# A change to a kernel

A Trainium2 kernel in Tile. Each change is traced through the code before it is run; then its result is given, and at the end why.

## The inputs

From the reference program:

~~~python
D_MODEL = 1024
BATCH = 1
SEQ = 256
DEPTH = 2
GRID_W = 64
CTX_LEN = 256
N_BRANCH = 4
BRANCH_W = 256
ML_HEADS = 4
ML_DH = 64
ML_CHUNK = 128
CONV_W = 3
DA_HEADS = 4
DA_DK = 32
DA_DV = 64
Q_BLOCK = 128
ROPE_BASE = 10000.0
FN_GROUPS = 4
FN_GD = 64
SG_GROUPS = 4
SG_GD = 64
SG_CHUNK = 128
D_FF = 2816
EPS = 1e-6
COL_SIZES = (2 * ML_HEADS * ML_DH, ML_HEADS * ML_DH, ML_HEADS * ML_DH, 4 * ML_HEADS,
             2 * DA_HEADS * DA_DK, 2 * DA_HEADS * DA_DK, DA_HEADS * DA_DV,
             FN_GROUPS * FN_GD, SG_GROUPS * SG_GD, SG_GROUPS * SG_GD, N_BRANCH * D_MODEL)
IN_WIDTH = sum(COL_SIZES)
kernel_name = 'hybrid_mlstm_diffattn_fnet_sgu_dit_trunk'
_first_inputs = setup_inputs
_narrow_inputs = setup_inputs
~~~

The reference program's inputs, by name, type and shape:

~~~text
x: float32 [1, 256, 1024]
c: float32 [1, 1024]
ctx: float32 [1, 256, 1024]
c_ctx: float32 [1024]
w_ada: float32 [2, 1024, 6144]
b_ada: float32 [2, 6144]
norm_g: float32 [2, 4, 1024]
w_in: float32 [2, 1024, 6672]
ml_conv_w: float32 [2, 3, 512]
ml_conv_b: float32 [2, 512]
ml_gate_b: float32 [2, 2, 2, 4]
ml_norm: float32 [2, 256]
da_lam: float32 [2, 4, 32]
da_subln: float32 [2, 64]
sg_norm: float32 [2, 256]
sg_w: float32 [2, 4, 128, 128]
sg_b: float32 [2, 4, 128]
w_branch: float32 [2, 4, 256, 1024]
w_out: float32 [2, 1024, 1024]
ffn_up: float32 [2, 1024, 5632]
ffn_conv_w: float32 [2, 3, 2816]
ffn_conv_b: float32 [2, 2816]
ffn_down: float32 [2, 2816, 1024]
~~~

## The kernel

This version passes the check below. Parts that the changes do not touch are left out, as marked.

~~~python
import math
from contextlib import ExitStack, contextmanager
import numpy as np
import concourse.bass as bass
import concourse.tile as tile
from concourse import mybir
from concourse._compat import with_exitstack
F32 = mybir.dt.float32
F32R = mybir.dt.float32r
I32 = mybir.dt.int32
AF = mybir.ActivationFunctionType
ALU = mybir.AluOpType
AX = mybir.AxisListType
PSUM = bass.MemoryType.PSUM
D = 1024
KD = 8
T = 512
FF = 2816
# ... lines 19 to 25 stand in the diff
V_G, V_BA, V_MW, V_MB, V_FW, V_FB, V_GB, V_END = 0, 32, 80, 92, 96, 162, 184, 185
B_ML, B_SG, B_SUB, B_LAM, B_END = 0, 256, 512, 576, 704
@with_exitstack
def trunk_kernel(ctx: ExitStack, tc: tile.TileContext, I, out):
    nc = tc.nc
    per = ctx.enter_context(tc.tile_pool(name="per", bufs=1))
    vp = ctx.enter_context(tc.tile_pool(name="vp", bufs=2))
    lp = ctx.enter_context(tc.tile_pool(name="lp", bufs=1))
    rawp = ctx.enter_context(tc.tile_pool(name="rawp", bufs=CFG["raw"]))
    hip = ctx.enter_context(tc.tile_pool(name="hip", bufs=CFG["hi"]))
    lop = ctx.enter_context(tc.tile_pool(name="lop", bufs=CFG["hi"]))
    hp = ctx.enter_context(tc.tile_pool(name="hp", bufs=1))
    tiny = ctx.enter_context(tc.tile_pool(name="tiny", bufs=4))
    wk = ctx.enter_context(tc.tile_pool(name="wk", bufs=2))
    mmp = ctx.enter_context(tc.tile_pool(name="mmp", bufs=CFG["mm"], space=PSUM))
    axp = ctx.enter_context(tc.tile_pool(name="axp", bufs=8 - CFG["mm"], space=PSUM))
    drp = ctx.enter_context(tc.tile_pool(name="drp", bufs=2, space=bass.MemoryType.DRAM))
    cst = per.tile([128, C_END], F32, name="cst")
    idr = per.tile([128, 36], F32R, name="idr")
    ident = cst[:, C_ID:C_ID + 128]
    onec = cst[:, C_ONE:C_ONE + 1]
    def aux(name="aux"):
        return axp.tile([128, 512], F32, tag="aux", name=name)
    def mmb(name="mm"):
        return mmp.tile([128, 512], F32, tag="mm", name=name)
    turn = [0.0, CFG["tb"]]
    todo = []
    sq = []
# ... lines 54 to 58 left out
    def open_ada(stack, side, ns):
        pool = stack.enter_context(tc.tile_pool(name="adap", bufs=1, side=side))
# ... lines 61 to 63 left out
    def init_ada(ad):
# ... lines 65 to 67 left out
        e = pool.tile([128, 1024], F32, name="ar", tag="ar", bufs=2)
        for st in range(ns):
            nc.scalar.activation(out=e, in_=scb[:, st, :], func=AF.Tanh, scale=0.5)
            nc.vector.scalar_tensor_tensor(out=scb[:, st, :], in0=e, scalar=1.0, in1=scb[:, st, :],
                                           op0=ALU.add, op1=ALU.mult)
    def tick(n=1, after=None):
        for _ in range(n):
            if todo:
                if after is None:
                    todo.pop(0)()
                else:
                    with tc.issue_after(after):
                        todo.pop(0)()
    def wload(src, n=1024):
        raw = rawp.tile([128, 1024], F32, tag="raw", name="raw")
        nc.sync.dma_start(out=raw[:, :n], in_=src)
        wn[0] += 1
        hpool, lpool = (hip, lop)
        if more and more_on and wn[0] % (CFG["hi"] + CFG["x1"]) >= CFG["hi"]:
            hpool, lpool = more
        hi = hpool.tile([128, 1024], F32R, tag="hi", name="hi")
        lo = lpool.tile([128, 1024], F32R, tag="lo", name="lo")
        with after(hold[0]):
            nc.scalar.copy(hi[:, :n], raw[:, :n])
# ... lines 92 to 96 left out
        e.tensor_tensor(out=lo[:, :n], in0=raw[:, :n], in1=hi[:, :n].bitcast(F32), op=ALU.subtract)
        return hi, lo
    def mm3(ps, a, b, start, stop):
        nc.tensor.matmul(ps, a[0], b[0], start=start, stop=False)
        nc.tensor.matmul(ps, a[0], b[1], start=False, stop=False)
        nc.tensor.matmul(ps, a[1], b[0], start=False, stop=stop)
    def gemm(ps, wt, act, c0, c1, ks=range(KD), w0=0, first=True, last=True):
        n = len(ks)
        for i, k in enumerate(ks):
            s = slice((w0 + i) * 128, (w0 + i + 1) * 128)
            mm3(ps, (wt[0][:, s], wt[1][:, s]), (act[k][0][:, c0:c1], act[k][1][:, c0:c1]),
                first and i == 0, last and i == n - 1)
# ... lines 109 to 111 left out
    def rsqrt(v, n, post=1.0):
        y = tiny.tile([128, 16], F32, tag="rs_y", name="rs_y")
# ... lines 114 to 136 left out
    def rstd_rows(st, n, spread=True):
        nt = n // 128
# ... lines 139 to 151 left out
        P["bv"] = lp.tile([128, B_END], F32, tag="bv", name="bv")
# ... lines 153 to 155 left out
    def ada_main(n, sct, pool):
        ps = aux("ada")
        for kh in range(2):
            raw = pool.tile([128, 1024], F32, tag="ada_w", name="ada_w", bufs=CFG["nst"])
            nc.sync.dma_start(out=raw, in_=I["w_ada"][n, kh])
            for j in range(4):
                at = nc.tensor.matmul(ps[32 * j:32 * j + 32, 0:256], sct[:, kh * 4 + j, :],
# ... lines 163 to 167 left out
    def ada_fin(n, sb, mod, vec):
        p2 = aux("ada2")
        for i in range(2):
            at = nc.tensor.matmul(p2[:, 2 * i:2 * i + 2], sb[:, i * 128:(i + 1) * 128], cst[:, C_SEL:C_SEL + 2],
# ... lines 172 to 177 left out
    def ada_row(ad, i, m, ns, mod, vec):
        pool, scb, junk = ad
        raw = pool.tile([128, 1024], F32, tag="ar", name="ar", bufs=2)
        nc.sync.dma_start(out=raw, in_=I["w_adaT"][i])
        for st in range(ns):
# ... lines 183 to 200 left out
    class Stat:
        def __init__(self, n, plan):
            self.n, self.plan, self.st, self.acc = n, plan, None, None
        def flush(self, last):
            first = self.st is None
# ... lines 206 to 211 left out
            t = wk.tile([128, 512], F32, tag="sq" if lone or p[k] != "n" else "acc", name="sq", bufs=2)
# ... lines 213 to 247 left out
        def take(self, m, ps, c0, c1, add=False, stat=False, i=0):
# ... lines 249 to 279 left out
    def x_to_tokens(pool):
        for t in range(2):
            xt.append(pool.tile([128, D], F32, name=f"xt{t}"))
# ... lines 283 to 288 left out
    def row_of(G, tag, scale):
        pt = aux("row")
# ... lines 291 to 311 left out
    class TokOut:
# ... lines 313 to 315 left out
        def mm(self, t, d, a, w, first, last):
# ... lines 317 to 321 left out
            jk = wk.tile([128, 512], F32, tag="sq", name="jk")
            nc.scalar.activation(out=jk, in_=self.acc[t][d], func=AF.Square, accum_out=self.ss[t][:, d:d + 1])
            y = wk.tile([128, 512], F32, tag="acc", name="yt")
# ... lines 325 to 350 left out
            jk = wk.tile([128, 512], F32, tag="sq", name="jk")
# ... lines 352 to 373 left out
    def start(stp):
# ... lines 375 to 387 left out
        ps = [mmb("f0"), mmb("f1")]
# ... lines 389 to 416 left out
        def shifted(i):
            ks = slice(2 * i, 2 * i + 2)
            nc.vector.tensor_copy(Bh[:, ks, :], mod[:, ks, :])
            nc.vector.tensor_tensor(out=Bl[:, ks, :], in0=mod[:, ks, :], in1=Bh[:, ks, :].bitcast(F32), op=ALU.subtract)
            for k in (2 * i, 2 * i + 1):
                for c0 in (0, 256):
                    s = c0 // 256
                    xk = x0[k][:, c0:c0 + 256]
                    nc.scalar.activation(out=h[k][0][:, c0:c0 + 256], in_=xk, func=AF.Identity, bias=mod[:, k, s:s + 1],
                                         scale=1.0)
# ... lines 427 to 445 left out
        nb = CFG["nb"]
        for j in range(7):
# ... lines 448 to 456 left out
            if j >= 3:
                if j >= 7 - nb:
                    bmain(j - 7 + nb)
                proj(j - 3)
        def bstep(i):
            bmain(nb + i)
            if i + nb <= 5:
                for q in range(4) if i + nb == 5 else []:
                    bproj(q)
            if i + nb == 5:
                bs = wk.tile([128, 512], F32, tag="t2", name="bs")[:, 0:256]
                nc.vector.tensor_scalar(out=bs[0:2, :], in0=pb[0][0:2, 0:256], scalar1=256.0, scalar2=None, op0=ALU.mult)
                pt = aux("bwt")
                for c in range(2):
                    nc.tensor.transpose(pt[:, 2 * c:2 * c + 2], bs[0:2, c * 128:(c + 1) * 128], ident[0:2, 0:2])
                nc.vector.tensor_copy(bw, pt[:, 0:4].rearrange("p (c s) -> p c s", c=2))
        return h, (ps, bstep, bw)
    def layer(l):
        last = l == 1
        Pl = P[l]
        vec, bv = Pl["vec"], Pl["bv"]
        load_layer2(l, Pl)
        lam_init = 0.8 - 0.6 * math.exp(-0.3 * l)
        TQ = 256 if last else 512
        NTQ = TQ // 128
        mod = mods[l]
        ns = 1 if last else 2
        i0 = 32 if last else -16
        if l == 1:
# ... lines 486 to 488 left out
            xtp = ctx.enter_context(tc.tile_pool(name="xtp", bufs=1, side="right"))
            for nm in ("hi2", "lo2"):
                more.append(ctx.enter_context(tc.tile_pool(name=nm, bufs=CFG["x1"], side="right")))
        with ExitStack() as es:
            es1 = ExitStack()
            zap = es.enter_context(tc.tile_pool(name="zap", bufs=1))
            es4 = ExitStack()
            if l == 0:
                h, pre = start(es4.enter_context(tc.tile_pool(name="stp", bufs=1)))
            brp = es1.enter_context(tc.tile_pool(name="brp", bufs=3, side="right"))
            za = [zap.tile([128, TQ], F32, name=f"za{m}", tag=f"za{m}") for m in range(KD)]
            z = []
            br = {}
            def new_br(g):
                br[g] = [(brp.tile([128, TQ], F32R, name=f"bh{k}", tag=f"bh{k}"),
                          brp.tile([128, TQ], F32R, name=f"bl{k}", tag=f"bl{k}")) for k in range(2)]
            def split_out(dst, src, scale=None):
                if scale is None:
                    nc.scalar.copy(dst[0], src)
                    nc.vector.tensor_tensor(out=dst[1], in0=src, in1=dst[0].bitcast(F32), op=ALU.subtract)
                else:
                    nc.scalar.activation(out=dst[0], in_=src, func=AF.Copy, scale=scale)
                    nc.vector.scalar_tensor_tensor(out=dst[1], in0=src, scalar=scale, in1=dst[0].bitcast(F32),
                                                   op0=ALU.mult, op1=ALU.subtract)
            def hot():
                return later(-CFG["hot"] if last else 0)
            def tm_proj(i, nt, take, wt=None):
                wt = wt or [wload(I["w_tm"][l, i, kh]) for kh in range(2)]
                for t2 in range(0, nt, 2):
                    ps = mmb()
                    for t in range(2):
                        c = (t2 + t) * 128
                        for k in range(KD):
                            w = wt[k // 4]
                            s = slice((k % 4) * 256, (k % 4 + 1) * 256)
                            mm3(ps[:, t * 256:(t + 1) * 256], (h[k][0][:, c:c + 128], h[k][1][:, c:c + 128]),
                                (w[0][:, s], w[1][:, s]), k == 0, k == KD - 1)
                    take(t2, ps.rearrange("p (t c) -> p t c", t=2))
            def finish_heads(g, hs, t2, wmul, wbc, post):
                sq = wk.tile([128, 512], F32, tag="t1", name="fsq")
                hv = hs[:, t2:t2 + 2, :].rearrange("p t (h d) -> p (t h) d", d=64)
                sv = sq.rearrange("p (a d) -> p a d", d=64)
                if CFG["fa"]:
                    nc.scalar.activation(out=sq.rearrange("p (t c) -> p t c", t=2), in_=hs[:, t2:t2 + 2, :], func=AF.Square)
                else:
                    nc.gpsimd.tensor_tensor(out=sv, in0=hv, in1=hv, op=ALU.mult)
                v = tiny.tile([128, 16], F32, tag="rs_v", name="rs_v")[:, :8]
                nc.vector.tensor_reduce(out=v, in_=sv, axis=AX.X, op=ALU.add)
                nc.vector.tensor_scalar(out=v, in0=v, scalar1=1.0 / 64, scalar2=EPS, op0=ALU.mult, op1=ALU.add)
                r = rsqrt(v, 8, post)
                nc.vector.tensor_tensor(out=sv, in0=hv, in1=r.rearrange("p (a o) -> p a o", o=1).to_broadcast([128, 8, 64]),
                                        op=ALU.mult)
                (nc.vector if CFG["fd"] else nc.gpsimd).tensor_tensor(out=wbc(sq), in0=wbc(sq), in1=wmul, op=ALU.mult)
                for k in range(2):
                    pt = aux("pt")
                    for t in range(2):
                        nc.tensor.transpose(pt[:, t * 128:(t + 1) * 128],
# ... lines 546 to 559 stand in the diff
                    gemm(ps[:, :TQ], wb, br[g], 0, TQ, ks=range(2), w0=2 * (m % 4))
                    o = za[m] if first else sig
                    at = nc.vector.scalar_tensor_tensor(out=o, in0=sig, scalar=1.0, in1=ps[:, :TQ], op0=ALU.add,
                                                        op1=ALU.mult)
                    if not first:
# ... lines 565 to 571 stand in the diff
                new_br(2)
                ft = w2.tile([128, 4, 256], F32, name="ft")
                dft = w2.tile([128, F_END], F32, name="dft")
                nc.sync.dma_start(out=dft, in_=I["dft"])
                def take_f(t2, ps):
                    with hot():
                        nc.scalar.copy(ft[:, t2:t2 + 2, :], ps)
                if pre is None:
                    fps = [mmb("f0")]
                    wt = [wload(I["w_tm"][l, 4, kh]) for kh in range(2)]
                    for k in range(KD):
                        for t in range(NTQ):
                            tm_k(fps[0], h, wt[k // 4], t, k)
                else:
                    fps, bstep, bw = pre
                    bstep(0)
                for i, ps in enumerate(fps):
                    take_f(2 * i, ps.rearrange("p (t c) -> p t c", t=2))
                ns_ = NTQ // 2
                PQ = []
                for k in range(2):
                    pq = w2.tile([128, ns_, 256], F32, name=f"PQ{k}")
                    ps = aux("f1").rearrange("p (s c) -> p s c", s=2)
                    for s in range(ns_):
# ... lines 596 to 598 left out
                        if pre is not None:
                            bstep(1 + 2 * k + s)
                    with hot():
                        nc.scalar.copy(pq, ps[:, 0:ns_, :])
                    PQ.append(pq)
                if pre is not None:
                    bstep(5)
                for k in range(2):
                    pq = PQ[k]
                    if pre is not None:
                        nc.vector.tensor_tensor(out=pq[:, :, 0:1], in0=pq[:, :, 0:1],
                                                in1=bw[:, k, :].rearrange("p (s o) -> p s o", o=1), op=ALU.add)
                    pl, pu = aux("f2"), aux("f3")
# ... lines 612 to 619 left out
                    with hot():
# ... lines 621 to 624 left out
            def mlstm():
                es2 = ExitStack()
                w2 = es2.enter_context(tc.tile_pool(name="w2", bufs=1, side="right"))
                new_br(0)
                Bt = w2.tile([128, T], F32, name="mlB", tag="mlB")
                NM = w2.tile([128, T], F32, name="mlNM")
                uem = w2.tile([128, 2, 4, 64], F32, name="uem")
                nc.gpsimd.memset(Bt, 0.0)
                nc.gpsimd.memset(NM, 0.0)
                Gt = w2.tile([128, 4, 2, 2, 32], F32, name="Gt", tag="mlU")
                nc.gpsimd.memset(Gt, 0.0)
                v1 = w2.tile([128, 4, 4, 65], F32, name="v1")
                nc.gpsimd.memset(v1[:, :, :, 64:65], 1.0)
                wt = [wload(I["w_v"][l, :, 816 * i:min(816 * i + 816, 2176)], min(816, 2176 - 816 * i)) for i in range(3)]
                for t in range(4):
                    ps = mmb("v")
                    c = t * 128
                    for k in range(KD):
                        w = wt[k // 3]
                        s = slice((k % 3) * 272, (k % 3 + 1) * 272)
                        mm3(ps[:, 0:272], (h[k][0][:, c:c + 128], h[k][1][:, c:c + 128]), (w[0][:, s], w[1][:, s]),
                            k == 0, k == KD - 1)
                    nc.vector.tensor_copy(Gt[:, t, :, :, 0:4], ps[:, 256:272].rearrange("p (a b c) -> p a b c", a=2, b=2))
                    nc.scalar.copy(v1[:, t, :, 0:64], ps[:, 0:256].rearrange("p (h d) -> p h d", d=64))
                ps = aux("pg")
                for t in range(4):
                    nc.tensor.transpose(ps[:, t * 128:(t + 1) * 128], Gt[:, t].rearrange("p a b c -> p (a b c)"), ident)
                U = w2.tile([128, T], F32, name="mlU", tag="mlU")
                G = wk.tile([128, 512], F32, tag="sq", name="mlG")
                nc.scalar.activation(out=G, in_=ps, func=AF.Identity, bias=vec[:, V_GB:V_GB + 1], scale=1.0)
                E1 = wk.tile([128, 512], F32, tag="t1", name="mlE")
                L1 = wk.tile([128, 512], F32, tag="t2", name="mlL")
                r = slice(64, 128)
                nc.vector.scalar_tensor_tensor(out=E1[r], in0=G[r], scalar=-1.0, in1=G[r], op0=ALU.mult, op1=ALU.min)
                nc.scalar.activation(out=E1[r], in_=E1[r], func=AF.Exp)
                nc.scalar.activation(out=E1[r], in_=E1[r], func=AF.Ln, bias=1.0, scale=1.0)
                nc.vector.scalar_tensor_tensor(out=L1[r], in0=G[r], scalar=0.0, in1=E1[r], op0=ALU.min, op1=ALU.subtract)
                def scans(dst, src, po, pi, d0, op0, op1, init):
                    for d in range(2):
# ... lines 664 to 671 left out
                        for q in range(2):
                            a = d0[i].to_broadcast([4, 256]) if d0 is not None else src[i, rng[q]]
# ... lines 674 to 676 left out
                L2 = wk.tile([128, 512], F32, tag="acc", name="mlL2", bufs=CFG["acc"])
# ... lines 678 to 683 left out
                EM = wk.tile([128, 512], F32, tag="t1", name="mlEM")
                nc.vector.tensor_tensor(out=EM[q], in0=NM[q], in1=Bt[q], op=ALU.subtract)
                nc.scalar.activation(out=EM[q], in_=EM[q], func=AF.Exp)
                pu = aux("pu")
                pv_ = pu.rearrange("p (a t c) -> p a t c", a=2, t=4)
                for a, src in enumerate((U, EM)):
# ... lines 690 to 694 left out
                NMr = [w2.tile([128, T], F32R, name=f"NMr{i}", tag=tg)[0:36] for i, tg in ((0, "mlB"), (1, "mlU"))]
                nc.vector.tensor_copy(NMr[0][:, :TQ], NM[q, :TQ])
                nc.vector.tensor_tensor(out=NMr[1][:, :TQ], in0=NM[q, :TQ], in1=NMr[0][:, :TQ].bitcast(F32), op=ALU.subtract)
                qk = []
                for j in range(4):
                    n = TQ if j < 2 else T
                    wt = wload(I["w_qk"][l, j])
                    ps = mmb("qk")
                    gemm(ps[:, :n], wt, h, 0, n)
                    w = lambda i: vec[:, V_MW + 4 * i + j:V_MW + 4 * i + j + 1]
                    a = w2.tile([128, n], F32, name=f"qk{j}")
                    nc.scalar.activation(out=a[:, :n], in_=ps[:, :n], func=AF.Identity, bias=vec[:, V_MB + j:V_MB + j + 1],
                                         scale=w(1))
# ... lines 708 to 713 left out
                    th = wk.tile([128, 512], F32, tag="sig", name="th")
                    nc.scalar.activation(out=th[:, :n], in_=a[:, :n], func=AF.Tanh, scale=0.5)
                    nc.vector.scalar_tensor_tensor(out=a[:, :n], in0=th[:, :n], scalar=1.0, in1=a[:, :n],
                                                   op0=ALU.add, op1=ALU.mult)
                    qk.append(a)
                wo = w2.tile([128, NTQ, 256], F32, name="wo")
                def take_o(t2, ps):
                    th = wk.tile([128, 512], F32, tag="t2", name="tho").rearrange("p (t c) -> p t c", t=2)
                    nc.scalar.activation(out=th, in_=ps, func=AF.Tanh, scale=0.5)
# ... lines 723 to 726 left out
                tm_proj(0, NTQ, take_o)
                hs = w2.tile([128, NTQ, 256], F32, name="hs")
                if last and CFG["xw"] == 0:
                    x_to_tokens(xtp)
                for hd in range(4):
                    kc, p0 = 2 + hd // 2, 64 * (hd % 2)
                    pr = slice(p0, p0 + 64)
                    Ws = []
                    for d in range(2):
                        row = hd + 32 * d
                        nb = aux("nb")
                        for i in range(2):
                            nc.tensor.matmul(nb[:, :TQ], idr[0:36, row:row + 1].to_broadcast([36, 128]), NMr[i][:, :TQ],
                                             start=(i == 0), stop=(i == 1))
                        W = w2.tile([128, 9 if last else 10, 128], F32, name="W", tag="W", bufs=CFG["W"])
                        mask = cst[:, C_MF:C_MF + 128] if d == 0 else cst[:, C_MB:C_MB + 128]
                        u = lambda j: uem[:, 0, j, row:row + 1]
                        for j in range(NTQ):
                            nc.vector.scalar_tensor_tensor(out=W[:, j, :], in0=nb[:, j * 128:(j + 1) * 128], scalar=u(j),
                                                           in1=mask, op0=ALU.add, op1=ALU.add)
                        nc.scalar.activation(out=W[:, 0:NTQ, :], in_=W[:, 0:NTQ, :], func=AF.Exp)
                        for j in (2, 3):
                            nc.scalar.activation(out=W[:, 2 * j:2 * j + 2, :].rearrange("p a b -> p (a b)"), in_=nb[:, 0:256],
                                                 func=AF.Exp, bias=u(j), scale=1.0)
                        sj, tj = (0, 1) if d == 0 else (1, 0)
                        nc.scalar.activation(out=W[:, 8, :], in_=nb[:, tj * 128:(tj + 1) * 128], func=AF.Exp, bias=u(sj), scale=1.0)
                        if not last:
                            nc.scalar.activation(out=W[:, 9, :], in_=nb[:, (2 + tj) * 128:(3 + tj) * 128], func=AF.Exp,
                                                 bias=u(2 + sj), scale=1.0)
# ... lines 756 to 761 stand in the diff
                    SL = aux("SL")
                    for j in range(2):
                        nc.tensor.matmul(SL[:, j * 256:(j + 1) * 256], kT[pr, j * 128:(j + 1) * 128], qT[pr, 0:256],
                                         start=True, stop=True)
                    SLv = SL.rearrange("p (b c) -> p b c", c=128)
                    for d in range(2):
                        mulw(d, 0, 2, SLv[:, 0:4:3, :])
                        mulw(d, 8, 9, SLv[:, 1 + d:2 + d, :])
                    for j in (2, 3):
                        SC = aux("SC")
                        nc.tensor.matmul(SC[:, :TQ], kT[pr, j * 128:(j + 1) * 128], qT[pr, 0:TQ], start=True, stop=True)
                        SCv = SC.rearrange("p (b c) -> p b c", c=128)
                        for d in range(2):
                            mulw(d, 2 * j, 2 * j + 2, SCv[:, 0:2, :])
                            if not last:
# ... lines 777 to 782 stand in the diff
                        nu = aux("nu")
                        nv = nu[:, 0:260].rearrange("p (t c) -> p t c", c=65)
                        sj, tj = (0, 1) if d == 0 else (1, 0)
                        for t in range(NTQ):
                            if t < 2:
                                terms = [(4 + t, 2), (6 + t, 3), (t, t)] + ([(8, sj)] if t == tj else [])
                            else:
                                terms = [(t, t)] + ([(9, 2 + sj)] if t == 2 + tj else [])
                            for i, (slot, s) in enumerate(terms):
                                nc.tensor.matmul(nv[:, t, :], W[:, slot, :], v1[:, s, hd, :], start=(i == 0),
                                                 stop=(i == len(terms) - 1))
                        de = tiny.tile([128, 4, 1], F32, tag="de", name="de")[:, 0:NTQ]
                        den = nv[:, 0:NTQ, 64:65]
                        em = uem[:, 1, 0:NTQ, row:row + 1]
                        nc.vector.tensor_copy(de, den)
                        nc.vector.scalar_tensor_tensor(out=de, in0=de, scalar=-1.0, in1=de, op0=ALU.mult, op1=ALU.max)
                        nc.vector.tensor_tensor(out=de, in0=de, in1=em, op=ALU.max)
                        nc.vector.reciprocal(out=de, in_=de)
                        hv = hs[:, 0:NTQ, hd * 64:(hd + 1) * 64]
                        if d == 0:
                            nc.vector.tensor_tensor(out=hv, in0=nv[:, 0:NTQ, 0:64], in1=de.to_broadcast([128, NTQ, 64]),
                                                    op=ALU.mult)
                        else:
                            tm = wk.tile([128, 512], F32, tag="t2", name="tm")[:, 0:NTQ * 64].rearrange(
                                "p (t c) -> p t c", c=64)
                            nc.vector.tensor_tensor(out=tm, in0=nv[:, 0:NTQ, 0:64], in1=de.to_broadcast([128, NTQ, 64]),
                                                    op=ALU.mult)
                            nc.gpsimd.tensor_tensor(out=hv, in0=hv, in1=tm, op=ALU.add)
                for t2 in range(0, NTQ, 2):
                    finish_heads(0, hs, t2, wo[:, t2:t2 + 2, :], lambda s: s.rearrange("p (t c) -> p t c", t=2), 0.5)
                es2.close()
            def diff_tiles():
                dp = es3.enter_context(tc.tile_pool(name="dp", bufs=1, side="right"))
                return ([dp.tile([128, nt, 256], F32, name=f"dqk{i}") for i, nt in ((0, NTQ), (1, 4))],
                        dp.tile([128, 4, 256], F32, name="dvt"))
            def diff(dqk, dvt):
                es2 = ExitStack()
                w2 = es2.enter_context(tc.tile_pool(name="w2", bufs=1, side="right"))
                new_br(1)
                lam = tiny.tile([128, 4], F32, tag="lam", name="lam")
                lt = wk.tile([128, 512], F32, tag="t2", name="lt")
# ... lines 824 to 826 left out
                nc.vector.tensor_reduce(out=lam[:, 0:2], in_=ltv, axis=AX.X, op=ALU.add)
                nc.scalar.activation(out=lam[:, 0:2], in_=lam[:, 0:2], func=AF.Exp)
                nc.vector.tensor_tensor(out=lam[:, 2:3], in0=lam[:, 1:2], in1=lam[:, 0:1], op=ALU.subtract)
                neglam = tiny.tile([128, 1], F32, tag="neglam", name="neglam")
                nc.vector.tensor_scalar(out=neglam, in0=lam[:, 2:3], scalar1=-lam_init, scalar2=None, op0=ALU.add)
                def take_rope(dst):
                    def f(t2, ps):
                        if t2 >= 2:
                            nc.scalar.copy(dst[:, t2:t2 + 2, :], ps)
                            return
                        for t in range(2):
                            sw = wk.tile([128, 512], F32, tag="t2", name="sw")[:, 0:256]
# ... lines 839 to 851 left out
                tm_proj(1, NTQ, take_rope(dqk[0]))
                tm_proj(2, 4, take_rope(dqk[1]))
                def take_dv(t2, ps):
                    nc.scalar.copy(dvt[:, t2:t2 + 2, :], ps)
                tm_proj(3, 4, take_dv)
                dh = w2.tile([128, 4, 256], F32, name="dh")
                sc = 32 ** -0.5
                def stacked(i, g, nt):
                    sl = w2.tile([128, nt, 4, 32], F32R, name=f"sl{i}", tag=f"sl{i}", bufs=2)
                    src = dqk[i][:, 0:nt, g * 32:(g + 1) * 32].rearrange("p t (o d) -> p t o d", o=1).to_broadcast(
                        [128, nt, 2, 32])
                    hi, lo = (sl[:, :, 0:4:3, :], sl[:, :, 1:3, :]) if i == 0 else (sl[:, :, 0:4:2, :], sl[:, :, 1:4:2, :])
                    nc.scalar.copy(hi, src)
                    nc.vector.tensor_tensor(out=lo, in0=src, in1=hi.bitcast(F32), op=ALU.subtract)
                    pt = aux("pt")
                    for t in range(nt):
                        nc.tensor.transpose(pt[:, t * 128:(t + 1) * 128],
                                            sl[:, t, :, :].rearrange("p a d -> p (a d)").bitcast(F32), ident)
                    o = w2.tile([128, nt * 128], F32R, name=f"st{i}", tag=f"st{i}", bufs=2)
                    if i == 0:
                        nc.scalar.copy(o, pt[:, :nt * 128])
# ... lines 873 to 917 stand in the diff
                                 lambda s: s.rearrange("p (a c) -> p a c", c=64), 1.0 - lam_init)
                es2.close()
            def sgu():
                es2 = ExitStack()
                w2 = es2.enter_context(tc.tile_pool(name="w2", bufs=1, side="right"))
                new_br(3)
                ug = []
                for j in range(2):
                    wt = wload(I["w_u"][l, j])
                    ps = mmb("u")
                    gemm(ps[:, :TQ], wt, h, 0, TQ)
                    a = w2.tile([128, T], F32, name=f"ug{j}")
                    with hot():
                        nc.scalar.activation(out=a[:, :TQ], in_=ps[:, :TQ], func=AF.Gelu_apprx_tanh)
                    ug.append(a)
                gv = w2.tile([128, 4, 256], F32, name="gv")
                sgw = w2.tile([128, 4, 128], F32, name="sgw")
                sgb = w2.tile([128, 2, 128], F32, name="sgb")
                nc.sync.dma_start(out=sgw, in_=I["sgw"][l])
                nc.sync.dma_start(out=sgb, in_=I["sgb"][l])
                sums = tiny.tile([128, 8], F32, tag="sums", name="sums")
                def take_sv(t2, ps):
                    for t in range(2):
                        with hot():
                            nc.scalar.activation(out=gv[:, t2 + t, :], in_=ps[:, t, :], func=AF.Gelu_apprx_tanh,
                                                 accum_out=sums[:, t2 + t:t2 + t + 1])
                tm_proj(5, NTQ, take_sv)
                mean = tiny.tile([128, 4], F32, tag="mean", name="mean")
                nc.vector.tensor_scalar(out=mean[:, :NTQ], in0=sums[:, :NTQ], scalar1=1.0 / 256, scalar2=None, op0=ALU.mult)
                for t in range(NTQ):
                    nc.vector.tensor_scalar(out=gv[:, t, :], in0=gv[:, t, :], scalar1=mean[:, t:t + 1], scalar2=None,
                                            op0=ALU.subtract)
                    sq = wk.tile([128, 512], F32, tag="sq", name="sq")
                    nc.scalar.activation(out=sq[:, :256], in_=gv[:, t, :], func=AF.Square, accum_out=sums[:, 4 + t:5 + t])
                v = tiny.tile([128, 16], F32, tag="rs_v", name="rs_v")[:, :NTQ]
                nc.vector.tensor_scalar(out=v, in0=sums[:, 4:4 + NTQ], scalar1=1.0 / 256, scalar2=EPS, op0=ALU.mult, op1=ALU.add)
                r = rsqrt(v, NTQ)
                for t in range(NTQ):
                    nc.vector.scalar_tensor_tensor(out=gv[:, t, :], in0=gv[:, t, :], scalar=r[:, t:t + 1],
                                                   in1=bv[:, B_SG:B_SG + 256], op0=ALU.mult, op1=ALU.mult)
                for k in range(2):
                    ps = aux("sg")
                    for t in range(NTQ):
# ... lines 961 to 964 left out
                    sp = wk.tile([128, 512], F32, tag="t1", name="sp")
                    nc.vector.tensor_tensor(
                        out=sp[:, :TQ].rearrange("p (t c) -> p t c", c=128),
                        in0=ps[:, :TQ].rearrange("p (t c) -> p t c", c=128),
                        in1=sgb[:, k:k + 1, :].to_broadcast([128, NTQ, 128]), op=ALU.add)
                    nc.vector.tensor_tensor(out=sp[:, :TQ], in0=sp[:, :TQ], in1=ug[k][:, :TQ], op=ALU.mult)
                    split_out(br[3][k], sp[:, :TQ])
                es2.close()
            def open_z():
                zp = es.enter_context(tc.tile_pool(name="zp", bufs=1))
                z.extend((zp.tile([128, TQ], F32R, name=f"zh{k}"), zp.tile([128, TQ], F32R, name=f"zl{k}"))
                         for k in range(KD))
            es3 = ExitStack()
            fourier()
            sgu()
# ... lines 980 to 987 stand in the diff
                todo.extend((lambda m=m: ada_row(ad, i0 + m, m, ns, mod, vec))
# ... lines 989 to 1000 stand in the diff
            A2 = mod_scale(vec, mod, 4, 2, True, ns)
            if l == 0:
                for c0 in (0, 256):
                    xp = (ctx if c0 == 0 else es_ctx).enter_context(tc.tile_pool(name=f"xp{c0}", bufs=1, side="right"))
                    x[c0] = [xp.tile([128, 256], F32, name=f"x{c0}_{k}") for k in range(KD)]
                    for k in range(KD):
                        nc.sync.dma_start(out=x[c0][k], in_=I["xT"][:, k, c0:c0 + 256])
            yn = None if last else YNorm(zap, TQ, "za")
            def out_gemm(parts, act, src, yn, ks, w0=0, n=1024, add=False, stat=False, lag=0, nt=0):
                kept = {}
                late = []
                for c0, c1 in parts:
                    ms = list(range(KD))
                    if kept:
                        ms = ms[::-1]
                    for i, m in enumerate(ms):
                        wt = kept.pop(m, None) or wload(src(m), n)
                        if c0 == 0 and len(parts) > 1 and m >= KD - CFG["keep"]:
                            kept[m] = wt
                        ps = mmb("o")
                        if c0 == 0 and i < lag:
                            gemm(ps[:, :c1 - c0], wt, act, c0, c1, ks=ks[:-1], last=False)
                            late.append((m, wt, ps, i))
                            if i < lag - 1:
                                continue
                        else:
                            gemm(ps[:, :c1 - c0], wt, act, c0, c1, ks=ks)
                            late.append((m, None, ps, i))
                        for m, wt, ps, j in late:
                            if wt is not None:
                                gemm(ps[:, :c1 - c0], wt, act, c0, c1, ks=ks[-1:], w0=len(ks) - 1, first=False)
                            yn.take(m, ps[:, :c1 - c0], c0, c1, add, stat, j)
                            tick(nt)
                        late = []
                    yield (c0, c1)
            parts = [(0, 256)] if last else [(0, 256), (256, 512)]
            h2 = new_h()
            if last:
                xap = es.enter_context(tc.tile_pool(name="xap", bufs=1))
                xa = [xap.tile([128, D], F32, name=f"xa{t}") for t in range(2)]
                to = TokOut(g1)
                ws = {}
                for k in range(KD):
                    ws[k] = wload(I["w_or"][k])
                    if k == CFG["ka"]:
                        arow = row_of(A2, "sig", 1.0)
                    if k < KD - CFG["kh"]:
                        for t in range(2):
                            for d in range(2):
                                to.mm(t, d, z[k], ws[k], k == 0, False)
                hb = {}
                h1 = lambda t: lambda: tok_h1(t, xa, arow, hb)
                re = lambda t: lambda: to.residual(t)
                def late():
                    with later(-CFG["ph"]):
                        to.residual(1)
                        tok_h1(1, xa, arow, hb)
                to.finish(z, ws, KD - CFG["kh"], KD, {(0, 0): [], (0, 1): [re(0)], (1, 0): [h1(0)], (1, 1): [late]},
                          nc.gpsimd if CFG["yp"] & 1 else None)
                if CFG["ev"]:
                    for k in range(KD):
                        for t in range(2):
                            tok_h2(t, k, h2, mod[:, 24:32], hb)
                else:
                    for t in range(2):
                        for k in range(KD):
                            tok_h2(t, k, h2, mod[:, 24:32], hb)
            for c0, c1 in [] if last else out_gemm(parts, z, lambda m: I["w_out"][l, m], yn, range(KD), stat=True):
                with later(CFG["p1"] if c0 else 0):
                    yn.add_to_x(c0, c1, G1)
                    make_h(h2, c0, c1, A2, mod, 24, CFG["g2"] if last else CFG["g1"])
# ... lines 1072 to 1074 left out
        with ExitStack() as es:
            yp = es.enter_context(tc.tile_pool(name="yp", bufs=1))
            ap = es.enter_context(tc.tile_pool(name="ap", bufs=2))
            fp = es.enter_context(tc.tile_pool(name="fp", bufs=10))
            yn = None if last else YNorm(yp, TQ)
            def up(i, wa, wg, c0, c1, f, mix=False):
# ... lines 1081 to 1083 left out
                if mix:
                    for k in range(KD):
                        for p, w in ((pa, wa), (pg, wg)):
                            gemm(p[:, :n], w, h2, c0, c1, ks=[k], w0=k, first=k == 0, last=k == KD - 1)
# ... lines 1088 to 1092 left out
                nc.scalar.activation(out=a[:, :n], in_=pa[:, :n], func=AF.Identity, bias=vec[:, V_FB + i:V_FB + i + 1],
                                     scale=w(1))
# ... lines 1095 to 1115 left out
            def ups(i0, i1):
                for i in range(i0, i1):
# ... lines 1118 to 1120 left out
                    w2 = [wload(I["w_up"][l, i, q]) for q in range(2)]
                    hold[:] = [None, False]
                    at = up(i, w2[0], w2[1], 0, TQ, f[i], last and i == 0 and CFG["mix"])
# ... lines 1124 to 1129 left out
            if not last:
# ... lines 1131 to 1134 left out
                for c0, c1 in parts:
                    for j in range(nu) if c0 == 0 else range(nu - 1, -1, -1):
                        w2 = kept.pop(j, None) or [wload(I["w_up"][l, j, q]) for q in range(2)]
# ... lines 1138 to 1141 left out
            if last:
                ws = {}
                n1 = KF - CFG["kt"]
                to = TokOut(None)
# ... lines 1146 to 1160 left out
            for s, (a, b) in enumerate([] if last else SEGS):
                ups(nu, min(b + 1, KF))
                nu = min(b + 1, KF)
                nk = b - a
# ... lines 1165 to 1222 left out
def ins_of(i):
    return i.ins if hasattr(i, "ins") else i
# ... lines 1225 to 1281 left out
def kernel(**inputs):
# ... lines 1283 to 1286 left out
    I = {n: nc.dram_tensor(n, v.shape, mybir.dt.from_np(v.dtype), kind="ExternalInput").ap() for n, v in arrays.items()}
# ... lines 1288 to 1292 left out
~~~

## The check

Each version is built for the chip and then run in the instruction-level simulator with its race detector on. The run must end, and the outputs must be finite and agree with the reference within bounds. A version can fail by a data race, a semaphore race, a deadlock, NaN or inf, wrong values, a read of memory that it has not written, or a refusal by the build. The simulator fills memory that was never written with NaN and refuses most reads of bytes that still belong to an earlier tile. Tile gives a tile its slot at its first write; tiles of one tag take their slots in the order in which the code first writes them, while other ready work may be reordered; a deadlock over slots is found when the kernel is built. The race detector takes semaphore waits and drains, with what follows from them, as order. Queue order serves between TensorE's matmuls and transposes, except in the row-tile case below; on another engine it does not order a compute instruction's write after an earlier compute instruction's read, whatever the distance. It also counts as data races, when nothing orders them, two engines on one PSUM bank and 32-partition quadrant, reads included; two matmuls from different row tiles of one tiling mode into one bank and quadrant; and two Pool instructions in which different Q7 cores both read or both write the same 16 partitions, the cores being counted from each operand's start partition. A wait on an engine's compute instruction covers its earlier compute instructions. Most reads of SBUF or PSUM bytes last written under another tensor's name are refused, padding included.

## Change 1, to the kernel above

~~~diff
--- before.py
+++ after.py
@@ -19,7 +19,7 @@
 KF = 22
 EPS = 1e-6
 SEGS = ((0, 6), (6, 14), (14, 22))
-CFG = dict(hi=4, raw=4, tb=0.6, tw=0.8, tw1=1.0, x1=2, mm=3, paddk=8, tk=4, acc=2, xw=0, hd=1, hq=3, na=48, tu=3, to=1, ka=2, yp=0, ph=400, xq=0, ev=0, kh=4, kt=4, ld=2, fa=1, fd=1, dl=2, W=2, h0=3, mix=1, mix0=0, keep=4, hot=400, p1=0, p2=0, lag=4, rj=1, nst=5, nb=4, fw=(0, 2), g0="nddddddd", g1="nddddddn", g2="nnnnnnnn", g3="nnnnnnnn", te=0.65)
+CFG = dict(hi=4, raw=4, tb=0.6, tw=0.8, tw1=1.0, x1=2, mm=3, paddk=8, tk=4, acc=2, xw=0, m2=0, f0=0, f1=1, f2=1, n0=1, n1=1, hd=1, hq=3, na=48, tu=3, to=1, ka=2, yp=0, ph=400, xq=0, ev=0, kh=4, kt=4, ld=2, fa=1, fd=1, dl=2, W=2, h0=3, mix=1, mix0=0, keep=4, hot=400, p1=0, p2=0, lag=4, rj=1, nst=5, nb=4, fw=(0, 2), g0="nddddddd", g1="nddddddn", g2="nnnnnnnn", g3="nnnnnnnn", te=0.65)
 C_ID, C_MF, C_MB, C_RC, C_RS, C_SEL, C_ONE, C_END = 0, 128, 256, 384, 448, 512, 514, 515
 F_DFT, F_CD, F_SD, F_ND, F_END = 0, 512, 640, 768, 896
 RS = -27.0 / 32
@@ -546,14 +546,17 @@
                                             sq[:, t * 256 + k * 128:t * 256 + (k + 1) * 128], ident)
                     c = t2 * 128
                     split_out((br[g][k][0][:, c:c + 256], br[g][k][1][:, c:c + 256]), pt[:, 0:256])
-            def merge(g, first=False, final=False, ticks=(1,)):
+            def merge(g, first=False, final=False):
                 wb = None
                 for m in range(KD):
                     wt = wload(I["w_gate"][l, m, g])
                     if m % 4 == 0:
                         wb = wload(I["w_branch"][l, g, m // 4])
                     ps = mmb("gt")
-                    gemm(ps[:, :TQ], wt, h, 0, TQ)
+                    gemm(ps[:, :TQ], wt, h, 0, TQ, ks=range(4), last=False)
+                    if not final:
+                        yield
+                    gemm(ps[:, :TQ], wt, h, 0, TQ, ks=range(4, KD), w0=4, first=False)
                     sig = wk.tile([128, 512], F32, tag="sig", name="sig")[:, :TQ]
                     nc.scalar.activation(out=sig, in_=ps[:, :TQ], func=AF.Tanh, scale=0.5)
                     ps = mmb("yb")
@@ -565,7 +568,15 @@
                         (nc.vector if final else nc.gpsimd).tensor_tensor(out=za[m], in0=za[m], in1=sig, op=ALU.add)
                     if final:
                         split_out(z[m], za[m], 0.5)
-                    tick(ticks[m % len(ticks)], ins_of(at))
+                    tick(1, ins_of(at))
+                    yield
+            units = []
+            def fill(n):
+                for _ in range(n):
+                    while units:
+                        if next(units[0], 0) is None:
+                            break
+                        units.pop(0)
             def fourier():
                 es2 = ExitStack()
                 w2 = es2.enter_context(tc.tile_pool(name="w2", bufs=1, side="right"))
@@ -756,6 +767,7 @@
                         Ws.append(W)
                     qT = qk[hd // 2]
                     kT = qk[kc]
+                    fill(CFG["n0"])
                     def mulw(d, a, b, s):
                         nc.vector.scalar_tensor_tensor(out=Ws[d][:, a:b, :], in0=s, scalar=0.03125, in1=Ws[d][:, a:b, :],
                                                        op0=ALU.mult, op1=ALU.mult)
@@ -777,6 +789,7 @@
                                 mulw(d, j, j + 1, SCv[:, j:j + 1, :])
                                 if j == 2 + d:
                                     mulw(d, 9, 10, SCv[:, 3 - d:4 - d, :])
+                    fill(CFG["n1"])
                     for d in range(2):
                         row = hd + 32 * d
                         W = Ws[d]
@@ -873,45 +886,65 @@
                     else:
                         nc.vector.tensor_copy(o, pt[:, :nt * 128])
                     return o
-                for hd in range(4):
-                    qs = [stacked(0, 2 * hd + c, NTQ) for c in range(2)]
-                    ks = [stacked(1, 2 * hd + c, 4) for c in range(2)]
-                    o = aux("do")
-                    for t in range(NTQ):
-                        k0, k1 = (0, 512) if t < 2 else (256, 512)
-                        nk = k1 - k0
-                        nm = tiny.tile([128, 2], F32, tag="nm", name="nm")
-                        sm = tiny.tile([128, 2], F32, tag="sm", name="sm")
-                        pss, Es = [], []
-                        for c in range(2):
-                            ps = aux("ds")
-                            nc.tensor.matmul(ps[:, :nk], qs[c][:, t * 128:(t + 1) * 128], ks[c][:, k0:k1],
-                                             start=True, stop=True)
-                            nc.vector.tensor_reduce(out=nm[:, c:c + 1], in_=ps[:, :nk], axis=AX.X, op=ALU.max, negate=True)
-                            pss.append(ps)
-                        nc.vector.tensor_scalar(out=nm, in0=nm, scalar1=sc, scalar2=None, op0=ALU.mult)
-                        for c in range(2):
-                            E = w2.tile([128, 512], F32, name="E", tag="E", bufs=3)
-                            nc.scalar.activation(out=E[:, :nk], in_=pss[c][:, :nk], func=AF.Exp, bias=nm[:, c:c + 1], scale=sc,
-                                                 accum_out=sm[:, c:c + 1])
-                            Es.append(E)
-                        nc.vector.reciprocal(out=sm, in_=sm)
-                        nc.vector.tensor_tensor(out=sm[:, 1:2], in0=sm[:, 1:2], in1=neglam, op=ALU.mult)
-                        nc.vector.tensor_scalar(out=Es[0][:, :nk], in0=Es[0][:, :nk], scalar1=sm[:, 0:1], scalar2=None,
-                                                op0=ALU.mult)
-                        nc.vector.scalar_tensor_tensor(out=Es[0][:, :nk], in0=Es[1][:, :nk], scalar=sm[:, 1:2],
-                                                       in1=Es[0][:, :nk], op0=ALU.mult, op1=ALU.add)
-                        pt = aux("pt")
-                        for b in range(nk // 128):
-                            nc.tensor.transpose(pt[:, b * 128:(b + 1) * 128], Es[0][:, b * 128:(b + 1) * 128], ident)
-                        aT = wk.tile([128, 512], F32, name="aT", tag="sq")
-                        nc.scalar.copy(aT[:, :nk], pt[:, :nk])
-                        for b in range(nk // 128):
-                            nc.tensor.matmul(o[:, t * 64:(t + 1) * 64], aT[:, b * 128:(b + 1) * 128],
-                                             dvt[:, k0 // 128 + b, hd * 64:(hd + 1) * 64], start=(b == 0),
-                                             stop=(b == nk // 128 - 1))
-                    nc.vector.tensor_copy(dh[:, 0:NTQ, hd * 64:(hd + 1) * 64],
-                                          o[:, 0:NTQ * 64].rearrange("p (t c) -> p t c", c=64))
+                st, ot = {}, {}
+                def stacks(hd):
+                    st[hd] = [[stacked(i, 2 * hd + c, nt) for c in range(2)] for i, nt in ((0, NTQ), (1, 4))]
+                def soft(hd, t):
+                    qs, ks = st[hd]
+                    k0, k1 = (0, 512) if t < 2 else (256, 512)
+                    nk = k1 - k0
+                    nm = tiny.tile([128, 2], F32, tag="nm", name="nm")
+                    sm = tiny.tile([128, 2], F32, tag="sm", name="sm")
+                    pss, Es = [], []
+                    for c in range(2):
+                        ps = aux("ds")
+                        nc.tensor.matmul(ps[:, :nk], qs[c][:, t * 128:(t + 1) * 128], ks[c][:, k0:k1],
+                                         start=True, stop=True)
+                        nc.vector.tensor_reduce(out=nm[:, c:c + 1], in_=ps[:, :nk], axis=AX.X, op=ALU.max, negate=True)
+                        pss.append(ps)
+                    nc.vector.tensor_scalar(out=nm, in0=nm, scalar1=sc, scalar2=None, op0=ALU.mult)
+                    for c in range(2):
+                        E = w2.tile([128, 512], F32, name="E", tag="E", bufs=3)
+                        nc.scalar.activation(out=E[:, :nk], in_=pss[c][:, :nk], func=AF.Exp, bias=nm[:, c:c + 1], scale=sc,
+                                             accum_out=sm[:, c:c + 1])
+                        Es.append(E)
+                    nc.vector.reciprocal(out=sm, in_=sm)
+                    nc.vector.tensor_tensor(out=sm[:, 1:2], in0=sm[:, 1:2], in1=neglam, op=ALU.mult)
+                    nc.vector.tensor_scalar(out=Es[0][:, :nk], in0=Es[0][:, :nk], scalar1=sm[:, 0:1], scalar2=None,
+                                            op0=ALU.mult)
+                    nc.vector.scalar_tensor_tensor(out=Es[0][:, :nk], in0=Es[1][:, :nk], scalar=sm[:, 1:2],
+                                                   in1=Es[0][:, :nk], op0=ALU.mult, op1=ALU.add)
+                    return Es[0], k0 // 128, nk // 128
+                def turned(E, b0, n):
+                    pt = aux("pt")
+                    for b in range(n):
+                        nc.tensor.transpose(pt[:, b * 128:(b + 1) * 128], E[:, b * 128:(b + 1) * 128], ident)
+                    aT = wk.tile([128, 512], F32, name="aT", tag="sq")
+                    nc.scalar.copy(aT[:, :n * 128], pt[:, :n * 128])
+                    return aT
+                def attend(hd, t, aT, b0, n):
+                    if t == 0:
+                        ot[hd] = aux("do")
+                    o = ot[hd]
+                    for b in range(n):
+                        nc.tensor.matmul(o[:, t * 64:(t + 1) * 64], aT[:, b * 128:(b + 1) * 128],
+                                         dvt[:, b0 + b, hd * 64:(hd + 1) * 64], start=(b == 0), stop=(b == n - 1))
+                    if t == NTQ - 1:
+                        nc.vector.tensor_copy(dh[:, 0:NTQ, hd * 64:(hd + 1) * 64],
+                                              o[:, 0:NTQ * 64].rearrange("p (t c) -> p t c", c=64))
+                steps = [(hd, t) for hd in range(4) for t in range(NTQ)]
+                stacks(0)
+                cur = soft(*steps[0])
+                for i, (hd, t) in enumerate(steps):
+                    if t == 0 and hd < 3:
+                        stacks(hd + 1)
+                    fill(CFG["f0"])
+                    nxt = soft(*steps[i + 1]) if i + 1 < len(steps) else None
+                    fill(CFG["f1"])
+                    aT = turned(*cur)
+                    fill(CFG["f2"])
+                    attend(hd, t, aT, *cur[1:])
+                    cur = nxt
                 for t2 in range(0, NTQ, 2):
                     finish_heads(1, dh, t2,
                                  bv[:, B_SUB:B_SUB + 64].rearrange("p (o c) -> p o c", o=1).to_broadcast([128, 8, 64]),
@@ -980,8 +1013,9 @@
             if last:
                 more_on.append(1)
             dqk = diff_tiles()
+            units.extend([merge(2, True), merge(3)])
             mlstm()
-            merge(2, first=True)
+            units.append(merge(0))
             if not last or CFG["na"] < 40:
                 ad = open_ada(es, "left", ns)
                 init_ada(ad)
@@ -989,12 +1023,12 @@
                             for m in range(CFG["na"] if last else 16, 40))
             diff(*dqk)
             es3.close()
-            merge(3)
-            merge(0)
+            fill(64)
             G1 = mod_scale(vec, mod, 2, 1, False, ns)
             g1 = row_of(G1, "t1", RS) if last else None
             open_z()
-            merge(1, final=True)
+            units.append(merge(1, final=True))
+            fill(64)
             turn[1] = CFG["tw1"] if last else CFG["tw"]
             es1.close()
             tick(len(todo))
~~~

### Trace

1. Hunks in order.
- CFG gains `m2=0, f0=0, f1=1, f2=1, n0=1, n1=1`; only the f and n keys are read by printed lines.
- `merge` becomes a generator: the gate gemm is split into ks 0..3 and 4..7 of one "mm" bank, with a yield between when not final and a yield after each m.
- `units` and `fill(n)` are new; they step the generators.
- `mlstm` gets `fill(CFG["n0"])` before the score matmuls and `fill(CFG["n1"])` before the numerators.
- `diff` is cut into `stacks`, `soft`, `turned` and `attend`, run one step ahead. Tags: sl0, sl1, st0, st1, E (w2), "sq" (wk), nm and sm (tiny), "aux" (PSUM).
- The driver appends merges to `units` and drains with `fill(64)`.

2. Split gate gemm. First half: `ks=range(4), last=False`, so start at k=0 and no stop. Second half: `ks=range(4, KD), w0=4, first=False`. Weight columns are `(w0+i)*128`: 0..511, then 512..1023. Act index k runs 0..7. The accumulation group stays open across a yield, but in its own "mm" bank; the Trainium skill's PSUM page says a first_mm clears only its own bank and quadrants, so work between the halves in other banks leaves it alone. Numerically this is the old gemm.

3. `fill` semantics. `next(units[0], 0)` gives None at a yield, so the inner loop breaks; on exhaustion it gives 0 and the unit is popped. Thus fill(1) is one half-step. `mlstm`: 4 heads x 2 fills = 8 yields, so merge(2) has m=0..3 complete at the end of `mlstm`. Question: are weight slots held open over the `tm_proj` loads of `diff`? After yield 8 the gate tile of m=3 and the first wb have had their last use; m=4 loads a new wb. Nothing is held, so the hi/lo rings (4 slots, plus 2 in the last layer) do not jam there.

4. Does merge(0) run before br[0] exists? It is appended after `mlstm()` returns, and br[0] is written by `finish_heads(0, ...)` inside it. br[2] and br[3] come from `fourier` and `sgu`. The late binding of br[g] inside the generator finds keys already present.

5. `brp` has 3 buffers and four branches. new_br(1) is first written in `finish_heads(1, ...)`, after every fill of `diff`. Layer 0 (NTQ=4) has 16 steps x (0+1+1) = 32 yields; merge(2) needs only 8 more, so br[2] is read out before that write. Layer 1 (NTQ=2) has 8 steps, 16 yields, still enough. No slot cycle over bh/bl.

6. Ticks. `todo` is filled after `mlstm`, with m=16..39 in layer 0. Before `mod_scale(vec, mod, 2, 1, ...)` the ticks now are merge(2) m=4..7 plus 16, that is 20 against 16 before, so chunks 16..23 are there. `sig` lives only between yields. These places close.

7. Pipelined `diff`, first trips. Unchanged lines: `sl = w2.tile(..., tag=f"sl{i}", bufs=2)` and `o = w2.tile([128, nt * 128], F32R, name=f"st{i}", tag=f"st{i}", bufs=2)`. `stacks(0)` makes two st0 tiles (c=0,1) and two st1 tiles, which fills both slots of each tag. `cur = soft(0,0)` reads `qs[c][:, 0:128]` and `ks[c][:, 0:512]`.
Loop i=0, (hd,t)=(0,0): `if t == 0 and hd < 3: stacks(hd + 1)` runs now, before any other step of head 0. Its third and fourth st0 tiles, and likewise st1, need slots that st[0] holds.

8. Question: are the tiles of st[0] finished by then? In layer 0, `soft(0,1)`, `soft(0,2)` and `soft(0,3)` still read them (t=1 reads columns 128:256 of qs, t=3 reads 384:512, all with ks). They are emitted as `nxt` at i=0, 1 and 2, after `stacks(1)`. So the copy into the new st0 tile must wait for matmuls later in the code. In the old code `qs`/`ks` of a head were made after the previous head's last t, so the slots always came free from earlier instructions.

9. Could reordering save it, by letting soft(0,1..3) go first? Other ready work may be reordered, but one tag keeps its order of first writes. Each `stacked` call takes `pt = aux("pt")`, written by transposes and freed only when the copy into `o` has read it. The sl tiles do not hold this back: their last readers are those transposes.
`stacks(1)` therefore puts four pt tiles into tag "aux", in order before the "ds" tiles of soft(0,1). `axp` has 8 - 3 = 5 slots. None of the four pts can be released: the two i=0 copies wait for st0 slots and the two i=1 copies for st1 slots. One slot remains.
soft(0,1): ds for c=0 takes slot 5. Its release is the Exp activation, which reads `nm[:, c:c+1]` after `nm` is scaled by one tensor_scalar over both columns; that needs the c=1 reduce, hence the ds of c=1, a sixth aux bank. It never gets one.

10. The cycle: ds(0,1,c=1) waits for an aux slot; the slots are held by four pts and ds(0,1,c=0); the pts wait for st slots; the st slots wait for soft(0,1), (0,2), (0,3). Checking the rest of the aux tag: the ds banks of soft(0,0) are freed by its E activations, and `do` is not yet written, so the count of 5 is the best case. Layer 1 with NTQ=2 has the same form, as soft(0,1) still follows `stacks(1)`.

11. Remaining places, briefly. `attend` allocates `do` at t==0 and copies it out at t==NTQ-1, and aT has two "sq" slots with one live; neither adds a fault. The E tag has 3 slots: step i+1's pair is made while Es[0] of step i is live, 3 in all, which just fits.

12. Weighing: the merge interleaving closes by counts. The double use of st0/st1 with bufs=2 is a wait cycle that does not depend on timing and occurs at layer 0, head 0. Slot cycles are found at the build, ahead of any race or value check. The forecast is a deadlock over slots.

Verdict before the run: it deadlocks (chance of passing: 4 in 100).

### Result

The version deadlocked.

~~~text
DeadlockException: Deadlock detected!
Tile bv_5087 (needed by I-8402, InstDMACopy from kernel.py::155) is waiting for a slot of tag 'bv' (without tag= or offset=, a tile's tag is its name) of pool 'lp' (bufs=1); all of that tag's slots are held by bv_94.
Tile st0_2340 (needed by I-2341, InstTensorCopy from kernel.py::885) is waiting for a slot of tag 'st0' (without tag= or offset=, a tile's tag is its name) of pool 'w2' (bufs=2); all of that tag's slots are held by st0_2283, st0_2293.
Tile st1_2360 (needed by I-2361, InstTensorCopy from kernel.py::887) is waiting for a slot of tag 'st1' (without tag= or offset=, a tile's tag is its name) of pool 'w2' (bufs=2); all of that tag's slots are held by st1_2303, st1_2313.
Tile ds_2377 (needed by I-2378, InstMatmult from kernel.py::901) is waiting for a slot of tag 'aux' of pool 'axp' (bufs=5); all of that tag's slots are held by ds_2374, pt_2335, pt_2345, pt_2355, pt_2365.
Tile sl0_3001 (needed by I-3002, InstTensorCopy from kernel.py::877) is waiting for a slot of tag 'sl0' (without tag= or offset=, a tile's tag is its name) of pool 'w2' (bufs=2); all of that tag's slots are held by sl0_2664, sl0_2674.
Tile sl1_3021 (needed by I-3022, InstTensorCopy from kernel.py::877) is waiting for a slot of tag 'sl1' (without tag= or offset=, a tile's tag is its name) of pool 'w2' (bufs=2); all of that tag's slots are held by sl1_2684, sl1_2694.
Tile ar_4030 (needed by I-4031, InstDMACopy from kernel.py::181) is waiting for a slot of tag 'ar' (without tag= or offset=, a tile's tag is its name) of pool 'adap' (bufs=2); all of that tag's slots are held by ar_3934, ar_3982.
Tile hi_4085 (needed by I-4087, InstTensorCopy from kernel.py::91) is waiting for a slot of tag 'hi' (without tag= or offset=, a tile's tag is its name) of pool 'hip' (bufs=4); all of that tag's slots are held by hi_3892, hi_3940, hi_3988, hi_4036.
[cut]
~~~

## Trying a fix

Steps 7 to 10 hold: st0_2340 and st1_2360 wait for both slots of their tags; ds_2377 is the sixth bank, behind ds_2374 and four pts. `stacks(hd + 1)` must follow the head's last `soft`, adding no buffers. The message is cut after hi_4085.

~~~diff
--- before.py
+++ after.py
@@ -937,5 +937,5 @@
                 cur = soft(*steps[0])
                 for i, (hd, t) in enumerate(steps):
-                    if t == 0 and hd < 3:
+                    if t == NTQ - 1 and hd < 3:
                         stacks(hd + 1)
                     fill(CFG["f0"])
~~~

At t = NTQ - 1 the head's last `soft` is already written, so every reader of the old st0 and st1 tiles precedes `stacks(hd + 1)`, still ahead of `soft(hd + 1, 0)`. Beside the live `do`, four aux slots turn over; E needs three of three and "sq" has room. No space total changes. The hi and ar waits carry later numbers and likely only follow the jam. A race or ordering fault that the build hid remains the main risk, a modest one. Chance of passing: 86 in 100.

The patched version passed the check.

The pass confirms that moving `stacks(hd + 1)` to the head's last `t` removes the slot cycle, and that the `hi` and `ar` waits were no separate fault; the patched version was not run on a chip. The patch cures the fault. It gives up part of the lead: the next head's stacks no longer precede the current head's remaining `soft` calls. One-step-ahead `soft` and the fills stay, though no hunk was tested alone.

## Why change 1 failed

The deciding rule is the build's, seen in its message: a new tile of a full tag waits until an earlier holder is released, so the holder's remaining readers must not themselves wait on the new tile, directly or through slots of another tag. Here they wait through "aux": the four pts whose copies need the new st tiles hold four of its five banks, and the two ds tiles of `soft(0, 1)` need two. The limit `tag=f"st{i}", bufs=2` stands in the original kernel too. There a head's `qs` and `ks` were made after the previous head's last `t`, so two slots sufficed.

On a chip. The build stops while the instructions are being ordered, so no program exists and nothing reaches a chip.

The trace in hindsight. Steps 7 to 10 decided it and hold; the failing build bears out step 9's answer that reordering could not free the slots. Recounted: 4 heads x 2 fills give 8 yields, so merge(2) has m=0..3 done; 16 steps x 2 give 32 yields in layer 0 and 8 x 2 give 16 in layer 1; ticks are 4 + 8 + 8 = 20. The trace named no second fault, and the pass showed none. The failing build stopped before it could bear out the sums for br, E and "sq" in steps 5 and 11; the patched version passed with the same bufs for those tags.

To carry over. When a loop is software-pipelined and the next group's tiles are made early, check for each tag with few bufs that the readers of the old tiles can finish without the new tiles. Readers emitted before the new tiles' first write do not wait behind the new tiles, unless they do so through slots of another tag whose holders are released only by instructions that need the new tiles. Where some are emitted later, count the shared PSUM slots that the waiting copies hold and see that enough are left for those readers.
